# Two-set bias staging for the AdaLN modulation units: row placement, load gating and the bias add

A Trainium2 kernel in raw Bass, reviewed for correctness before it was run.

## The reference

~~~python
import jax, jax.numpy as jnp
from jax import lax
import numpy as np
D_MODEL = 2048
BATCH = 1
SEQ = 256
DEPTH = 2
CHUNK = 64
N_MIXERS = 2
POOL_WINDOWS = (2, 4, 8, 16)
N_POOL_GROUPS = len(POOL_WINDOWS)
POOL_GROUP_DIM = D_MODEL // N_POOL_GROUPS
HGRN_EXPAND = 128
HGRN_HEADS = D_MODEL // HGRN_EXPAND
HGRN_DK = HGRN_EXPAND
HGRN_DV = D_MODEL // HGRN_HEADS
D_FF = -(-8 * D_MODEL // (3 * 256)) * 256
N_MOD = 6
EPS = 1e-6
kernel_name = 'hybrid_pool_hgrn2_adaln_trunk'
def rms_norm(x, gain):
    xf = x.astype(jnp.float32)
    y = xf * lax.rsqrt(jnp.mean(xf * xf, axis=-1, keepdims=True) + EPS)
    return (y * gain.astype(jnp.float32)).astype(x.dtype)
def pool_mixer(h, w_group, chan_scale):
    B, S, D = h.shape
    hg = h.astype(jnp.float32).reshape(B, S, N_POOL_GROUPS, POOL_GROUP_DIM)
    cs = jnp.cumsum(hg, axis=1)
    pos = jnp.arange(1, S + 1, dtype=jnp.float32)
    outs = []
    for g, w in enumerate(POOL_WINDOWS):
        csg = cs[:, :, g]
        lo = jnp.concatenate([jnp.zeros((B, w, POOL_GROUP_DIM), jnp.float32), csg[:, :S - w]], axis=1)
        mean = (csg - lo) / jnp.minimum(pos, float(w))[None, :, None]
        outs.append(mean - hg[:, :, g])
    d = jnp.stack(outs, axis=2).astype(h.dtype)
    y = jnp.einsum('bsgc,gcd->bsgd', d, w_group).reshape(B, S, D)
    return y * chan_scale
def hgrn_lower_bounds(lb_params):
    p = jax.nn.softmax(lb_params.astype(jnp.float32), axis=0)
    return jnp.cumsum(p, axis=0) - p[0]
def hgrn2_mixer(h, w_in, w_out, out_norm_gain, lower_bound):
    B, S, D = h.shape
    nc = S // CHUNK
    proj = h @ w_in
    q, f_pre, v, g_out = jnp.split(proj, 4, axis=-1)
    f = lower_bound + (1.0 - lower_bound) * jax.nn.sigmoid(f_pre.astype(jnp.float32))
    log_f = jnp.log(f)
    k = 1.0 - f
    def to_chunks(t, dh):
        return t.astype(jnp.float32).reshape(B, nc, CHUNK, HGRN_HEADS, dh).transpose(1, 0, 3, 2, 4)
    qc = to_chunks(q, HGRN_DK)
    kc = to_chunks(k, HGRN_DK)
    vc = to_chunks(v, HGRN_DV)
    bc = jnp.cumsum(to_chunks(log_f, HGRN_DK), axis=3)
    mask = jnp.tril(jnp.ones((CHUNK, CHUNK), dtype=bool))
    def step(state, xs):
        q_c, k_c, v_c, b_c = xs
        diff = b_c[:, :, :, None, :] - b_c[:, :, None, :, :]
        decay = jnp.exp(jnp.where(mask[:, :, None], diff, -jnp.inf))
        scores = jnp.einsum('bhtd,bhsd,bhtsd->bhts', q_c, k_c, decay)
        o = (jnp.einsum('bhts,bhsv->bhtv', scores, v_c)
             + jnp.einsum('bhtd,bhdv->bhtv', q_c * jnp.exp(b_c), state))
        b_end = b_c[:, :, -1, :]
        state = (state * jnp.exp(b_end)[..., None]
                 + jnp.einsum('bhsd,bhsv->bhdv', k_c * jnp.exp(b_end[:, :, None, :] - b_c), v_c))
        return state, o
    state0 = jnp.zeros((B, HGRN_HEADS, HGRN_DK, HGRN_DV), jnp.float32)
    _, o = lax.scan(step, state0, (qc, kc, vc, bc))
    o = o.transpose(1, 0, 3, 2, 4).reshape(B, S, HGRN_HEADS, HGRN_DV)
    o = o * lax.rsqrt(jnp.mean(o * o, axis=-1, keepdims=True) + EPS)
    o = o.reshape(B, S, D) * out_norm_gain.astype(jnp.float32) * jax.nn.silu(g_out.astype(jnp.float32))
    return o.astype(h.dtype) @ w_out
def swiglu(h, w_in, w_out):
    a, b = jnp.split(h @ w_in, 2, axis=-1)
    return (jax.nn.silu(a) * b) @ w_out
def setup_inputs(seed: int = 0) -> dict:
    key = jax.random.key(seed)
    ks = jax.random.split(key, 16)
    n_pool = (DEPTH + 1) // 2
    n_hgrn = DEPTH // 2
    D, G = D_MODEL, POOL_GROUP_DIM
    nrm = jax.random.normal
    f32 = jnp.float32
    return {
        'x': nrm(ks[0], (BATCH, SEQ, D), f32),
        'c': nrm(ks[1], (BATCH, D), f32),
        'norm_mix_gain': 1.0 + 0.02 * nrm(ks[2], (DEPTH, D), f32),
        'norm_ffn_gain': 1.0 + 0.02 * nrm(ks[3], (DEPTH, D), f32),
        'w_ada': 0.5 * D ** -0.5 * nrm(ks[4], (DEPTH, D, N_MOD * D), f32),
        'b_ada': 0.02 * nrm(ks[5], (DEPTH, N_MOD * D), f32),
        'pool_w': G ** -0.5 * nrm(ks[6], (n_pool, N_POOL_GROUPS, G, G), f32),
        'pool_scale': 1.0 + 0.02 * nrm(ks[7], (n_pool, D), f32),
        'hgrn_w_in': D ** -0.5 * nrm(ks[8], (n_hgrn, D, 4 * D), f32),
        'hgrn_w_out': D ** -0.5 * nrm(ks[9], (n_hgrn, D, D), f32),
        'hgrn_norm_gain': 1.0 + 0.02 * nrm(ks[10], (n_hgrn, D), f32),
        'hgrn_lb': 1.0 + 0.1 * nrm(ks[11], (DEPTH, D), f32),
        'w_ffn_in': D ** -0.5 * nrm(ks[12], (DEPTH, D, 2 * D_FF), f32),
        'w_ffn_out': D_FF ** -0.5 * nrm(ks[13], (DEPTH, D_FF, D), f32),
        'final_gain': 1.0 + 0.02 * nrm(ks[14], (D,), f32),
    }
def reference(x, c, norm_mix_gain, norm_ffn_gain, w_ada, b_ada, pool_w, pool_scale,
              hgrn_w_in, hgrn_w_out, hgrn_norm_gain, hgrn_lb, w_ffn_in, w_ffn_out, final_gain):
    lower_bounds = hgrn_lower_bounds(hgrn_lb)
    cond = jax.nn.silu(c)
    for layer in range(DEPTH):
        mod = cond @ w_ada[layer] + b_ada[layer]
        sh_m, sc_m, g_m, sh_f, sc_f, g_f = jnp.split(mod[:, None, :], N_MOD, axis=-1)
        h = rms_norm(x, norm_mix_gain[layer]) * (1.0 + sc_m) + sh_m
        j = layer // N_MIXERS
        if layer % N_MIXERS == 0:
            y = pool_mixer(h, pool_w[j], pool_scale[j])
        else:
            y = hgrn2_mixer(h, hgrn_w_in[j], hgrn_w_out[j], hgrn_norm_gain[j],
                            lower_bounds[layer].astype(jnp.float32))
        x = x + g_m * y
        h = rms_norm(x, norm_ffn_gain[layer]) * (1.0 + sc_f) + sh_f
        x = x + g_f * swiglu(h, w_ffn_in[layer], w_ffn_out[layer])
    return rms_norm(x, final_gain)
_drawn_inputs = setup_inputs
def setup_inputs(seed=0):
    import zlib
    import numpy as np
    out = dict(_drawn_inputs(seed))
    spreads = {}
    factors = {'norm_mix_gain': 5.737,
     'norm_ffn_gain': 6.68,
     'pool_scale': 8.0,
     'hgrn_norm_gain': 8.0,
     'hgrn_lb': 3.54,
     'final_gain': 2.781}
    for name, (base, spread) in spreads.items():
        noise = np.random.default_rng([zlib.crc32(name.encode()), seed]).standard_normal(out[name].shape)
        drawn = base * np.exp(spread * noise) if base else spread * noise
        out[name] = __import__('jax').numpy.asarray(drawn.astype(out[name].dtype))
    for name, factor in factors.items():
        out[name] = (out[name] * factor).astype(out[name].dtype)
    return out
~~~

## The kernel before

This version passed the check below.

Parts that the change does not touch are left out, as marked.

~~~python
from contextlib import ExitStack
import numpy as np
import concourse.bass as bass
from concourse import mybir
F32 = mybir.dt.float32
F32R = mybir.dt.float32r
BF16 = mybir.dt.bfloat16
ALU = mybir.AluOpType
ACT = mybir.ActivationFunctionType
AXX = mybir.AxisListType.X
P = 128
CH = 512
EPS = 1e-6
WINDOWS = (2, 4, 8, 16)
PAD = 16
LEVELS = (64, 32, 16, 8, 4, 2, 1)
LN_FLOOR = 2.0 ** -60
class Tally:
    def __init__(self):
        self.n = {}
    def get(self, name):
        return self.n.get(name, 0)
    def tick(self, name, k=1):
        self.n[name] = self.get(name) + k
def due(step, n, first, last):
    return [k for k in range(n) if first + k * (last - first + 1) // n == step]
def build(nc, x, c, norm_mix_gain, norm_ffn_gain, w_ada, b_ada, pool_w, pool_scale, hgrn_w_in,
          hgrn_w_out, hgrn_norm_gain, hgrn_lb, w_ffn_in, w_ffn_out, final_gain, out):
    D = x.shape[2]
    TB = x.shape[1] // P
    S = TB * P
    KD = D // P
    NCH = D // CH
    F = w_ffn_out.shape[1]
    KF = F // P
    NF = F // CH
    HG = CH // P
    HALF = KD // 2
    NL = 3 + len(LEVELS)
    UW = 2 * CH
    UB = UW // P
    RAW = 4
    SPL = 4
    ADA, ADA_HEAD = 4, 16
    PE_FOLDS, PE_COLUMNS = 8, 4
    AHEAD = 4
    NA = 9
    EVAC = 5
    TURN = 6
    UPD, WUPD = 16, 7
    SUM = 3
    LEVEL_AT, EVERY, EVERY_LAST, O_AT = 8, 5, 3, 3 * KD + 3
    C_A = NCH
    C_B = C_A + 2 * NA
    C_OUT0 = C_B + 2 * NF
    C_H = C_OUT0 + NCH
    C_WOUT = C_H + 4 * NCH
    C_IN1 = C_WOUT + NCH
    C_OUT1 = C_IN1 + 2 * NF
    STEPS = [HG] * NCH + [HALF] * (4 * NA) + [KD] * (2 * (NF - NA)) + [KF] * NCH + [KD] * (5 * NCH + 2 * NF) + [KF] * NCH
    START = [sum(STEPS[:n]) for n in range(len(STEPS) + 1)]
    def pairs_through(chunk):
        return START[chunk + 1] // 2
    A0, B0, H0, W0, IN1, OUT1 = (START[n] for n in (C_A, C_B, C_H, C_WOUT, C_IN1, C_OUT1))
    OUT0 = START[C_OUT0]
    FEATURES_B = A0 + 118
    SH_M, SC_M, G_M, SH_F, SC_F, G_F = range(6)
    HEAD = [(0, SH_M, 0), (0, SC_M, 0), (0, SH_M, 1), (0, SC_M, 1), (0, G_M, 0), (0, G_M, 1), (0, SH_F, 0), (0, SC_F, 0)]
    BEHIND = [((0, SH_F, 1), A0 + 2, A0 + 50, None), ((0, SC_F, 1), A0 + 56, A0 + 106, A0 + 116),
              ((0, G_F, 0), A0 + 118, A0 + 172, None), ((1, SH_M, 0), A0 + 180, A0 + 234, None),
              ((1, SH_M, 1), A0 + 242, A0 + 296, None), ((1, SC_M, 0), A0 + 304, OUT0 + 6, None),
              ((1, SC_M, 1), OUT0 + 14, OUT0 + 68, None), ((0, G_F, 1), OUT0 + 76, OUT0 + 132, OUT0 + 144),
              ((1, SH_F, 0), H0 + 20, H0 + 62, None), ((1, SH_F, 1), H0 + 68, H0 + 110, None),
              ((1, SC_F, 0), H0 + 116, H0 + 158, None), ((1, SC_F, 1), H0 + 164, H0 + 204, None),
              ((1, G_M, 0), H0 + 210, H0 + 246, None), ((1, G_M, 1), H0 + 254, W0 + 32, W0 + 43),
              ((1, G_F, 0), OUT1 - 116, OUT1 - 60, None), ((1, G_F, 1), OUT1 + 46, OUT1 + 84, OUT1 + 110)]
    UNITS = HEAD + [b[0] for b in BEHIND]
    SPAN = {len(HEAD) + n: b[1:3] for n, b in enumerate(BEHIND)}
    TAKE = {len(HEAD) + n: b[3] or b[2] + SUM + 8 for n, b in enumerate(BEHIND)}
    UNIT = {u: n for n, u in enumerate(UNITS)}
    def folded(u):
        if u >= len(HEAD):
            return 0, KD
        return (PE_FOLDS, KD) if is_gate(u) else (0, KD - PE_COLUMNS)
    def ada_slot(n):
        head = len(HEAD) * KD
        return (n % ADA_HEAD, n // ADA_HEAD) if n < head else (n % ADA, head // ADA_HEAD + (n - head) // ADA)
    def is_gate(u):
        return UNITS[u][1] in (G_M, G_F)
    ctx = ExitStack()
    with ctx:
        def sb(name, shape, dt=F32, where=ctx):
            return where.enter_context(nc.sbuf_tensor(name, shape, dt))
        def sem(name):
            return ctx.enter_context(nc.semaphore(name))
        ones = sb("ones", [P, P])
        cols = sb("cols", [P, P])
        cond = sb("cond", [P, KD])
        mod = sb("mod", [P, 2, 2 * KD])
        gain = sb("gain", [P, KD])
        zero = sb("zero", [P, KD])
        lower = sb("lower", [P, KD])
        upper = sb("upper", [P, KD])
        ssq = sb("ssq", [P, TB, NCH])
        rstd = sb("rstd", [P, TB])
        hn = sb("hn", [P, TB, HG])
        spare = sb("spare", [P, 1])
        bias = sb("bias", [33, CH])
        FILL = 192
        sb("fill", [P, FILL], mybir.dt.uint8)
        xs = sb("xs", [P, TB, D])
        h_hi = sb("h_hi", [P, KD, S], F32R)
        h_lo = sb("h_lo", [P, KD, S], F32R)
        raw = sb("raw", [P, RAW, 2, CH])
        w_hi = sb("w_hi", [P, SPL, 2, CH], F32R)
        w_lo = sb("w_lo", [P, SPL, 2, CH], F32R)
        ada = sb("ada", [P, ADA, UW])
        acc = sb("acc", [P, UW])
        feat = sb("feat", [P, 2, 2, S])
        gate = sb("gate", [P, 2, CH])
        tok = sb("tok", [P, TB, CH])
        with ExitStack() as pooling:
            pscale = sb("pscale", [P, NCH, CH], where=pooling)
            cond_rows = sb("cond_rows", [P, PE_FOLDS, P], where=pooling)
            padded = sb("padded", [P, HG, PAD + S], where=pooling)
            win = [sb(f"win{i}", [P, HG, PAD + S], where=pooling) for i in range(2)]
            diff = sb("diff", [P, HG, S], where=pooling)
            edge = sb("edge", [P, HG, PAD], where=pooling)
            inv = sb("inv", [P, PAD], where=pooling)
            lbt = sb("lbt", [P, 4, KD], where=pooling)
            rows = sb("rows", [P, P], where=pooling)
            ada_head = sb("ada_head", [P, ADA_HEAD - ADA, UW], where=pooling)
        with ExitStack() as partial:
            part_gate = sb("part_gate", [P, NF, TB, CH], where=partial)
            part_value = sb("part_value", [P, NA, TB, CH], where=partial)
        with ExitStack() as hgrn:
            fT = sb("fT", [P, HG, S], where=hgrn)
            kT = sb("kT", [P, HG, S], where=hgrn)
            bT = sb("bT", [P, HG, S], where=hgrn)
            qT = sb("qT", [P, HG, S], where=hgrn)
            dec = sb("dec", [P, 2, HG, S], where=hgrn)
            kdec = sb("kdec", [P, 2, HG, S], where=hgrn)
            qdec = sb("qdec", [P, 2, HG, P], where=hgrn)
            sdiag = sb("sdiag", [P, HG, TB, P], where=hgrn)
            scross = sb("scross", [P, HG, P], where=hgrn)
            smask = sb("smask", [P, HG * TB, P // 2], where=hgrn)
            vt = sb("vt", [P, TB, CH], where=hgrn)
            sg = sb("sg", [P, TB, CH], where=hgrn)
            og = sb("og", [P, TB, D], where=hgrn)
            keep = sb("keep", [P, HG * S], BF16, where=hgrn)
            masks = sb("masks", [P, len(LEVELS), P // 2], where=hgrn)
        g_hi = sb("g_hi", [P, KF, S], F32R)
        g_lo = sb("g_lo", [P, KF, S], F32R)
        ident = sb("ident", [P, P])
        junk = sb("junk", [P, CH], BF16)
        sq = fT[:, :, :].rearrange("p a s -> p (a s)").rearrange("p (t n) -> p t n", t=TB)
        feat_acc = feat[:, :, :, :].rearrange("p a b s -> p (a b s)")
        fgain = ada[:, 0:2].rearrange("p a n -> p (a n)")
        prod = [ctx.enter_context(nc.psum_tensor(f"prod{i}", [P, TB, CH], F32)) for i in range(2)]
        small = [ctx.enter_context(nc.psum_tensor(f"small{i}", [P, CH], F32)) for i in range(2)]
        modp = ctx.enter_context(nc.psum_tensor("modp", [P, 2, CH], F32))
        C_GMIX, C_GFFN, C_HGAIN, C_LB = KD, 3 * KD, 5 * KD, 6 * KD
        raw_loaded = [sem(f"raw_loaded{i}") for i in range(RAW)]
        ada_loaded = [sem(f"ada_loaded{i}") for i in range(ADA_HEAD)]
        ada_free = [sem(f"ada_free{i}") for i in range(ADA_HEAD)]
        params_loaded = sem("params_loaded")
        x_loaded = sem("x_loaded")
        bias_loaded = sem("bias_loaded")
        pscale_loaded = sem("pscale_loaded")
        rows_ready = sem("rows_ready")
        fgain_loaded = sem("fgain_loaded")
        stored = sem("stored")
        consts = sem("consts")
        hgrn_consts = sem("hgrn_consts")
        w_used = sem("w_used")
        unit_reduced = sem("unit_reduced")
        small_full = [sem(f"small_full{i}") for i in range(2)]
        hi_ready = sem("hi_ready")
        unit_taken = sem("unit_taken")
        cond_ready = sem("cond_ready")
        lb_exp = sem("lb_exp")
        squared = sem("squared")
        rstd_ready = sem("rstd_ready")
        table_ready = sem("table_ready")
        ghi_ready = sem("ghi_ready")
        silu_ready = sem("silu_ready")
        log_ready = sem("log_ready")
        dec_ready = sem("dec_ready")
        osq_ready = sem("osq_ready")
        orstd_ready = sem("orstd_ready")
        lo_ready = sem("lo_ready")
        unit_summed = sem("unit_summed")
        cols_ready = sem("cols_ready")
        lb_max = sem("lb_max")
        lb_ready = sem("lb_ready")
        var_step = sem("var_step")
        var_ready = sem("var_ready")
        gain_ready = sem("gain_ready")
        tok_ready = sem("tok_ready")
        hidden_ready = sem("hidden_ready")
        h_high = sem("h_high")
        h_ready = sem("h_ready")
        pool_step = sem("pool_step")
        pscale_ready = sem("pscale_ready")
        x_updated = sem("x_updated")
        f_ready = sem("f_ready")
        fT_ready = sem("fT_ready")
        b_ready = sem("b_ready")
        arg_ready = sem("arg_ready")
        qk_ready = sem("qk_ready")
        s_masked = sem("s_masked")
        s_ready = sem("s_ready")
        ovar_step = sem("ovar_step")
        ovar_ready = sem("ovar_ready")
        og_ready = sem("og_ready")
        y_ready = sem("y_ready")
        prod_free = [sem(f"prod_free{i}") for i in range(2)]
        small_free = [sem(f"small_free{i}") for i in range(2)]
        def evacuated(eng, chunk):
            eng.wait_ge(prod_free[chunk % 2], chunk // 2 + 1)
        def multiplied(eng, chunk):
            eng.wait_ge(w_used, pairs_through(chunk))
        def ada_buffer(slot):
            return ada[:, slot] if slot < ADA else ada_head[:, slot - ADA]
        def ada_arrived(eng, n):
            slot, before = ada_slot(n)
            eng.wait_ge(ada_loaded[slot], 16 * (before + 1))
        def ada_used(eng, n):
            slot, before = ada_slot(n)
            eng.wait_ge(ada_free[slot], before + 1)
        def unit_buffer(u):
            return feat_acc if u < len(HEAD) and u % 2 else acc[:, :]
        def buffer_uses(u):
            return u - 1 if u < len(HEAD) else max(u, len(HEAD) - 1) if u > len(HEAD) else len(HEAD) - 1
        block = ctx.enter_context(nc.Block())
        @block.sync
        def _(sp):
            t = Tally()
            def load_w(src):
                n = t.get("raw")
                slot = n % RAW
                if n >= RAW:
                    sp.wait_ge(lo_ready, n - RAW + 1)
                sp.dma_start(raw[:, slot], src.rearrange("(a p) n -> p a n", p=P)).then_inc(raw_loaded[slot], 16)
                t.tick("raw")
            def load_ada():
                u, k = t.get("ada") // KD, t.get("ada") % KD
                layer, section, half = UNITS[u]
                at = section * D + half * UW
                if k == ADA:
                    if u:
                        sp.wait_ge(unit_summed, 2 * u)
                    for r in range(2):
                        sp.dma_start(bias[32 * r:32 * r + 1, :],
                                     b_ada[layer:layer + 1, at + r * CH:at + (r + 1) * CH]).then_inc(bias_loaded, 16)
                slot, before = ada_slot(t.get("ada"))
                if before:
                    sp.wait_ge(ada_free[slot], before)
                sp.dma_start(ada_buffer(slot), w_ada[layer, k * P:(k + 1) * P, at:at + UW]).then_inc(ada_loaded[slot], 16)
                t.tick("ada")
            def load_unit(first=0, last=KD):
                for _ in range(first, last):
                    load_ada()
            def load_chunk(src, at, first, n, loaded=0):
                for s in range(n):
                    if s % 2 == 0 and s >= loaded:
                        k = first + s
                        load_w(src[k * P:(k + 2) * P, at:at + CH])
                    for span in SPAN.values():
                        for _ in due(t.get("step"), KD, *span):
                            load_ada()
                    t.tick("step")
            at = 0
            for src in (c, norm_mix_gain, norm_ffn_gain, hgrn_norm_gain, hgrn_lb):
                n = src.shape[0] * KD
                sp.dma_start(rows[at:at + n, :], src.rearrange("l (k p) -> (l k) p", p=P)).then_inc(params_loaded, 16)
                at += n
            load_unit()
            for tb in range(TB):
                sp.dma_start(xs[:, tb], x[0, tb * P:(tb + 1) * P, :]).then_inc(x_loaded, 16)
            load_unit()
            load_unit()
            load_chunk(pool_w[0, 0], 0, 0, HG)
            load_chunk(pool_w[0, 1], 0, 0, HG)
            load_unit()
            load_unit()
            load_chunk(pool_w[0, 2], 0, 0, HG)
            load_chunk(pool_w[0, 3], 0, 0, HG)
            sp.dma_start(pscale[:, :, :].rearrange("p a n -> p (a n)"),
                         pool_scale[0:1, :].to_broadcast([P, D])).then_inc(pscale_loaded, 16)
            load_unit()
            load_unit()
            load_unit(0, 10)
            for s in range(0, AHEAD, 2):
                load_w(w_ffn_in[0, s * P:(s + 2) * P, 0:CH])
            load_unit(10, KD)
            for part in range(2):
                for j in range(NA):
                    for o in range(2):
                        load_chunk(w_ffn_in[0], o * F + j * CH, part * HALF, HALF, 0 if part or j or o else AHEAD)
            for j in range(NA, NF):
                for o in range(2):
                    load_chunk(w_ffn_in[0], o * F + j * CH, 0, KD)
            for n in range(NCH):
                load_chunk(w_ffn_out[0], n * CH, 0, KF)
            load_chunk(hgrn_w_in[0], D, 0, KD)
            load_chunk(hgrn_w_in[0], 0, 0, KD)
            for i in range(NCH):
                load_chunk(hgrn_w_in[0], i * CH + 2 * D, 0, KD)
                load_chunk(hgrn_w_in[0], i * CH + 3 * D, 0, KD)
                if i + 1 < NCH:
                    load_chunk(hgrn_w_in[0], i * CH + (D + CH), 0, KD)
                    load_chunk(hgrn_w_in[0], i * CH + CH, 0, KD)
            for n in range(NCH):
                load_chunk(hgrn_w_out[0], n * CH, 0, KD)
            for j in range(NF):
                for o in range(2):
                    load_chunk(w_ffn_in[1], o * F + j * CH, 0, KD)
            for n in range(NCH):
                load_chunk(w_ffn_out[1], n * CH, 0, KF)
            assert t.get("ada") == KD * len(UNITS)
            for slot in range(2):
                ada_used(sp, t.get("ada") - ADA + slot)
            sp.dma_start(fgain, final_gain.rearrange("(a n) -> a n", a=1).to_broadcast([P, D])).then_inc(fgain_loaded, 16)
            for tb in range(TB):
                sp.wait_ge(y_ready, tb + 1)
                sp.dma_start(out[0, tb * P:(tb + 1) * P, :], xs[:, tb]).then_inc(stored, 16)
            sp.wait_ge(stored, 16 * TB)
        N_CONSTS = 4 + PAD + 1
        N_HGRN_CONSTS = 4 + 2 * len(LEVELS)
        @block.gpsimd
        def _(pool):
            pool.memset(ident[:, :], 0.0).then_inc(consts, 1)
            pool.memset(ones[:, :], 1.0).then_inc(consts, 1)
            pool.memset(zero[:, :], 0.0).then_inc(consts, 1)
            pool.memset(padded[:, :, 0:PAD], 0.0).then_inc(consts, 1)
            for n in range(PAD):
                pool.memset(inv[:, n:n + 1], 1.0 / (n + 1)).then_inc(consts, 1)
            pool.wait_ge(consts, 4 + PAD)
            pool.affine_select(out=ident[:, :], in_=ident[:, :], compare_op=ALU.not_equal, fill=1.0,
                               base=0, pattern=[[-1, P]], channel_multiplier=1).then_inc(consts, 1)
            multiplied(pool, C_H - 1)
            pool.memset(keep[:, :], 1.0).then_inc(hgrn_consts, 1)
            pool.memset(masks[:, :, :], 1.0).then_inc(hgrn_consts, 1)
            pool.memset(kdec[:, :, :, :], 0.0).then_inc(hgrn_consts, 1)
            pool.wait_ge(hgrn_consts, 3)
            pool.memset(keep[:, :].rearrange("p (n c) -> p n c", c=P)[:, :, 0:1], 0.0).then_inc(hgrn_consts, 1)
            for j, h in enumerate(LEVELS):
                m = masks[:, j, :].rearrange("p (b o) -> p b o", o=h)
# ... lines 350 to 357 left out
        def _(pe):
# ... lines 359 to 414 left out
            def sum_columns(u, first, last):
                pe.wait_ge(unit_summed, 2 * (u + 1))
                a = unit_buffer(u)
                for j in range(UB):
# ... lines 419 to 426 left out
            def reduce_unit(u):
# ... lines 428 to 431 left out
                a, begun = unit_buffer(u), u < len(HEAD)
                pe.wait_ge(unit_summed, 2 * (u + 1))
                if not begun:
                    pe.wait_ge(unit_taken, u)
# ... lines 436 to 615 left out
        def _(act):
# ... lines 617 to 673 left out
            def modulate(gains, shifts, n, into=None):
                for half in range(2):
# ... lines 676 to 678 left out
                    for j in range(2):
                        k = n * HG + 2 * half + j
                        dst = feat[:, half, j] if into is None else into[:, 2 * half + j, PAD:]
                        ins = act.activation(dst, small[half][:, j * S:(j + 1) * S], ACT.Identity,
                                             bias=shifts[:, k:k + 1], scale=gains[:, k:k + 1])
                    ins.then_inc(small_free[half], 1)
                    t.tick("h")
# ... lines 686 to 701 left out
            for k in range(PE_FOLDS):
                rows_k = act.activation(cond_rows[:, k], ones[:, :], ACT.Identity, bias=zero[:, 0:1], scale=cond[:, k:k + 1])
            rows_k.then_inc(rows_ready, 1)
            t.tick("small0")
# ... lines 706 to 839 left out
            chunk(lambda k: log_forget(k, 0))
            for i in range(NCH - 1):
                for part in range(4):
                    chunk(lambda k: group_work(part * KD + k, EVERY, i))
            chunk(lambda k: group_work(k, EVERY_LAST, NCH - 1))
            chunk(lambda k: group_work(KD + k, EVERY_LAST, NCH - 1))
            for k in range(2 * KD, LEVEL_AT + EVERY_LAST * (NL - 3) + 2):
                for j in range(NL - 2):
                    if k == LEVEL_AT + EVERY_LAST * j + 1:
                        decay(j)
            ahead()
            take(C_WOUT - 1, sg[:, :, :], ACT.Silu)
            t.tick("small0", NL // 2)
            t.tick("small1", NL // 2)
            def output_features(k):
                if k == 0:
                    modulate(cols[:, C_HGAIN:C_HGAIN + KD], zero, 0)
                    modulate(cols[:, C_HGAIN:C_HGAIN + KD], zero, 1)
                if k % HG == 0 and 2 <= k // HG < NCH - 1:
                    modulate(cols[:, C_HGAIN:C_HGAIN + KD], zero, k // HG)
                if k == (NCH - 2) * HG:
                    output_squares()
                if k == (NCH - 2) * HG + 1:
                    output_root()
                if k == KD - 2:
                    modulate(cols[:, C_HGAIN:C_HGAIN + KD], zero, NCH - 1)
            for n in range(NCH):
                def in_wout(k):
                    if n == 0:
                        output_features(k)
                    if n and k == WUPD + 4:
                        square_updated(n - 1)
                chunk(in_wout, 0 if n else AHEAD)
            ahead()
            sqrt_table()
            square_updated(NCH - 1)
            root()
            for j in range(NF):
                def in_gate(k):
                    if j == 0:
                        features(k, gain, mod[:, 1, 0:KD], 6)
                    if j and k in (TURN + 3, TURN + 4):
                        take_hidden(j - 1, k - TURN - 3)
                def in_value(k):
                    if k == EVAC:
                        take(C_IN1 + 2 * j, tok[:, :, :], ACT.Silu)
                chunk(in_gate, 0 if j else AHEAD)
                chunk(in_value)
            ffn_out(1)
        @block.vector
        def _(dve):
            t = Tally()
            def lo():
                n = t.get("pair")
                r, slot = n % RAW, n % SPL
                dve.wait_ge(hi_ready, n + 1)
                dve.tensor_tensor(w_lo[:, slot], raw[:, r], w_hi[:, slot], ALU.subtract).then_inc(lo_ready, 1)
                t.tick("pair")
            def ahead():
                for _ in range(AHEAD // 2):
                    lo()
            def chunk(after=None, done=0, before=None):
                for k in range(STEPS[t.get("chunk")]):
                    if before is not None:
                        before(k)
                    if k >= done and k % 2 == 0:
                        lo()
                    if after is not None:
                        after(k)
                    for span in SPAN.values():
                        for _ in due(t.get("step"), KD, *span):
                            fold()
                    t.tick("step")
                t.tick("chunk")
            def fold():
                u = t.get("unit")
                first, last = folded(u)
                k = first + t.get("folds")
                n = u * KD + k
                slot, _ = ada_slot(n)
                a = unit_buffer(u)
                if k == first and buffer_uses(u) > 0:
                    dve.wait_ge(unit_reduced, buffer_uses(u))
                ada_arrived(dve, n)
                if k == first:
                    ins = dve.tensor_scalar(a, ada_buffer(slot), cond[:, k:k + 1], None, ALU.mult)
                else:
                    ada_used(dve, n - 1)
                    ins = dve.scalar_tensor_tensor(a, ada_buffer(slot), cond[:, k:k + 1], a, ALU.mult, ALU.add)
                ins.then_inc(ada_free[slot], 1)
                t.tick("folds")
                if k == last - 1:
                    ada_used(dve, n)
                    dve.wait_ge(bias_loaded, 32 * (u + 1))
                    for r in range(2):
                        b = a[32 * r:32 * r + 1, r * CH:(r + 1) * CH]
                        dve.tensor_tensor(b, b, bias[32 * r:32 * r + 1, :], ALU.add).then_inc(unit_summed, 1)
                    t.tick("unit")
                    t.n["folds"] = 0
            def folds(n):
                for _ in range(n):
                    fold()
            def norm_root():
                dve.wait_ge(squared, t.get("sq"))
                dve.tensor_reduce(rstd[:, :], ssq[:, :, :], AXX, ALU.add).then_inc(var_step, 1)
                t.tick("var")
                dve.wait_ge(var_step, t.get("var"))
                dve.tensor_scalar(rstd[:, :], rstd[:, :], 1.0 / D, EPS, ALU.mult, ALU.add).then_inc(var_step, 1)
                t.tick("var")
                dve.wait_ge(var_step, t.get("var"))
                dve.reciprocal(rstd[:, :], rstd[:, :]).then_inc(var_ready, 1)
                t.tick("norm")
            def gains_of(gains, branch, first, n, unit):
                dve.wait_ge(unit_taken, unit + 1)
                dve.scalar_tensor_tensor(gain[:, first:first + n], mod[:, branch, KD + first:KD + first + n], 1.0,
                                         cols[:, gains + first:gains + first + n], ALU.add, ALU.mult).then_inc(gain_ready, 1)
            def norm_prepare(gains, branch, unit):
                gains_of(gains, branch, 0, KD, unit)
                norm_root()
            def normalise(n, turned=0):
                if n == 0:
                    dve.wait_ge(rstd_ready, t.get("norm"))
                if t.get("small1") + turned:
                    dve.wait_ge(small_full[1], t.get("small1") + turned)
                if t.get("upd"):
                    dve.wait_ge(x_updated, t.get("upd"))
                for tb in range(TB):
                    ins = dve.tensor_scalar(tok[:, tb], xs[:, tb, n * CH:(n + 1) * CH], rstd[:, tb:tb + 1], None, ALU.mult)
                ins.then_inc(tok_ready, 1)
            def split_h(src, k, n):
                dve.tensor_copy(h_hi[:, k:k + n], src).then_inc(h_high, 1)
                t.tick("hh")
                dve.wait_ge(h_high, t.get("hh"))
                return dve.tensor_tensor(h_lo[:, k:k + n], src, h_hi[:, k:k + n], ALU.subtract)
            def split_feat(n):
                for half in range(2):
                    t.tick(f"small{half}")
                    dve.wait_ge(small_free[half], t.get(f"small{half}"))
                    split_h(feat[:, half], n * HG + 2 * half, 2).then_inc(h_ready, 1)
            def features(k):
                if k == 0:
                    normalise(0)
                    for n in range(2):
                        normalise(n + 1, 1)
                        split_feat(n)
                if k % HG == 0 and k // HG >= 2:
                    if k // HG + 1 < NCH:
                        normalise(k // HG + 1, 1)
                    split_feat(k // HG)
            def update(chunk_at, at, gates, unit):
                par = chunk_at % 2
                multiplied(dve, chunk_at)
                dve.wait_ge(unit_taken, unit + 1)
                if t.get("upd"):
                    dve.wait_ge(x_updated, t.get("upd"))
                t.tick("upd")
                term = gates.unsqueeze(1).to_broadcast([P, TB, CH])
                dve.tensor_tensor(tok[:, :, :], prod[par][:, :, :], term, ALU.mult).then_inc(prod_free[par], 1)
                evacuated(dve, chunk_at)
                xc = xs[:, :, at * CH:(at + 1) * CH]
                dve.tensor_tensor(xc, xc, tok[:, :, :], ALU.add).then_inc(x_updated, 1)
                t.tick("sq", TB)
            dve.wait_ge(small_full[0], 1)
            dve.tensor_copy(cols[:, :], small[0][:, 0:P]).then_inc(small_free[0], 1)
            t.tick("small0")
            dve.wait_ge(small_free[0], 1)
            lb = cols[:, C_LB:C_LB + 2 * KD].rearrange("p (l k) -> p l k", l=2)
            dve.tensor_copy(lbt[:, 2:4], lb).then_inc(cols_ready, 1)
            dve.tensor_tensor(lbt[:, 0], lb[:, 0], lb[:, 1], ALU.max).then_inc(lb_max, 1)
            dve.wait_ge(lb_max, 1)
            dve.wait_ge(cols_ready, 1)
            for l in range(2):
                dve.tensor_tensor(lbt[:, 2 + l], lbt[:, 2 + l], lbt[:, 0], ALU.subtract).then_inc(lb_max, 1)
            dve.wait_ge(lb_exp, 1)
            dve.tensor_tensor(lbt[:, 0], lbt[:, 2], lbt[:, 3], ALU.add).then_inc(lb_ready, 1)
            dve.wait_ge(lb_ready, 1)
            dve.reciprocal(lbt[:, 1], lbt[:, 0]).then_inc(lb_ready, 1)
            dve.wait_ge(lb_ready, 2)
            for l in range(2):
                dve.tensor_tensor(lbt[:, 2 + l], lbt[:, 2 + l], lbt[:, 1], ALU.mult).then_inc(lb_ready, 1)
            dve.wait_ge(lb_ready, 4)
            dve.tensor_tensor(lbt[:, 0], lbt[:, 2], lbt[:, 3], ALU.add).then_inc(lb_ready, 1)
            dve.wait_ge(lb_ready, 5)
            dve.tensor_tensor(lower[:, :], lbt[:, 0], lbt[:, 2], ALU.subtract).then_inc(lb_ready, 1)
            dve.wait_ge(lb_ready, 6)
            dve.tensor_scalar(upper[:, :], lower[:, :], -1.0, 1.0, ALU.mult, ALU.add).then_inc(lb_ready, 1)
            dve.wait_ge(cond_ready, 1)
            t.tick("sq", NCH * TB)
            def pool_group(n, w, between):
                src, span, lo_end = padded, 1, 1
                def done(ins):
                    ins.then_inc(pool_step, 1)
# ... lines 1032 to 1038 left out
                while span < w:
                    dst = win[0] if src is not win[0] else win[1]
                    done(dve.tensor_tensor(dst[:, :, lo_end:], src[:, :, lo_end:],
                                           src[:, :, lo_end - span:PAD + S - span], ALU.add))
                    src, span = dst, 2 * span
                    lo_end += span
# ... lines 1045 to 1120 left out
            def add_gate(j):
                multiplied(dve, C_B + 2 * j)
                if j:
                    dve.wait_ge(small_full[1], t.get("small1"))
                dve.tensor_tensor(tok[:, :, :], prod[0][:, :, :], part_gate[:, j], ALU.add).then_inc(prod_free[0], 1)
            def add_value(j):
                multiplied(dve, C_B + 2 * j + 1)
                pv = part_value[:, j]
                dve.tensor_tensor(pv, prod[1][:, :, :], pv, ALU.add).then_inc(prod_free[1], 1)
                dve.wait_ge(silu_ready, j + 1)
                evacuated(dve, C_B + 2 * j + 1)
# ... lines 1132 to 1174 left out
            def forget(i):
# ... lines 1176 to 1178 left out
                for hd in range(HG):
                    ins = dve.tensor_scalar(fT[:, hd], fT[:, hd], upper[:, i * HG + hd:i * HG + hd + 1],
                                            lower[:, i * HG + hd:i * HG + hd + 1], ALU.mult, ALU.add)
                ins.then_inc(fT_ready, 1)
                t.tick("bs")
                dve.wait_ge(fT_ready, t.get("bs"))
                dve.tensor_scalar(kT[:, :, :], fT[:, :, :], -1.0, 1.0, ALU.mult, ALU.add)
                dve.tensor_scalar(dec[:, 0], fT[:, :, :], LN_FLOOR, None, ALU.max).then_inc(f_ready, 1)
            def cumulate():
                t.tick("logs")
                dve.wait_ge(log_ready, t.get("logs"))
                dve.tensor_tensor_scan(bT[:, :, :].rearrange("p a s -> p (a s)"), keep[:, :],
                                       dec[:, 1].rearrange("p a s -> p (a s)"), 0.0, ALU.mult, ALU.add).then_inc(b_ready, 1)
            def exponents(j):
                d = dec[:, j % 2]
# ... lines 1194 to 1216 left out
            def scores(k):
# ... lines 1218 to 1238 left out
                dve.tensor_tensor(target, target, smask[:, :, :].rearrange("p n s -> p (n s)").rearrange("p (n h) -> p n h", h=h),
                                  ALU.add).then_inc(s_ready if k == NL - 1 else s_masked, 1)
                if k < NL - 1:
                    t.tick("sm")
            def output_norm():
# ... lines 1244 to 1247 left out
                dve.tensor_reduce(hn[:, :, :].rearrange("p a b -> p (a b)"),
                                  sq.rearrange("p a (b s) -> p (a b) s", s=P), AXX, ALU.add).then_inc(ovar_step, 1)
                t.tick("ov")
                dve.wait_ge(ovar_step, t.get("ov"))
                dve.tensor_scalar(hn[:, :, :], hn[:, :, :], 1.0 / P, EPS, ALU.mult, ALU.add).then_inc(ovar_step, 1)
                t.tick("ov")
                dve.wait_ge(ovar_step, t.get("ov"))
# ... lines 1255 to 1338 left out
_NAMES = ["x", "c", "norm_mix_gain", "norm_ffn_gain", "w_ada", "b_ada", "pool_w", "pool_scale", "hgrn_w_in",
          "hgrn_w_out", "hgrn_norm_gain", "hgrn_lb", "w_ffn_in", "w_ffn_out", "final_gain"]
def kernel(**inputs):
# ... lines 1342 to 1345 left out
    for name in _NAMES:
        a = np.ascontiguousarray(inputs[name])
        arrays[f"in_{name}"] = a
        args.append(nc.dram_tensor(f"in_{name}", a.shape, mybir.dt.from_np(a.dtype), kind="ExternalInput").ap())
    out = nc.dram_tensor("out", inputs["x"].shape, F32, kind="ExternalOutput").ap()
# ... lines 1351 to 1354 left out
~~~

## The change

The bias row of each modulation unit was staged in one pair of partitions, so the load queue had to wait until the previous unit had been summed before it could fetch the next bias. The change gives `bias` a second pair of rows, 64 and 96, and alternates the pairs by unit parity. The loads then wait only for the unit before the previous one. The bias is added at the matching partition of the accumulator, where the sum over partitions picks it up as before.

~~~diff
--- before.py
+++ after.py
@@ -104,9 +104,9 @@
         ssq = sb("ssq", [P, TB, NCH])
         rstd = sb("rstd", [P, TB])
         hn = sb("hn", [P, TB, HG])
         spare = sb("spare", [P, 1])
-        bias = sb("bias", [33, CH])
+        bias = sb("bias", [97, CH])
         FILL = 192
         sb("fill", [P, FILL], mybir.dt.uint8)
         xs = sb("xs", [P, TB, D])
         h_hi = sb("h_hi", [P, KD, S], F32R)
@@ -247,12 +247,13 @@
                 u, k = t.get("ada") // KD, t.get("ada") % KD
                 layer, section, half = UNITS[u]
                 at = section * D + half * UW
                 if k == ADA:
-                    if u:
-                        sp.wait_ge(unit_summed, 2 * u)
+                    if u > 1:
+                        sp.wait_ge(unit_summed, 2 * (u - 1))
                     for r in range(2):
-                        sp.dma_start(bias[32 * r:32 * r + 1, :],
+                        row = 64 * (u % 2) + 32 * r
+                        sp.dma_start(bias[row:row + 1, :],
                                      b_ada[layer:layer + 1, at + r * CH:at + (r + 1) * CH]).then_inc(bias_loaded, 16)
                 slot, before = ada_slot(t.get("ada"))
                 if before:
                     sp.wait_ge(ada_free[slot], before)
@@ -931,10 +932,11 @@
                 if k == last - 1:
                     ada_used(dve, n)
                     dve.wait_ge(bias_loaded, 32 * (u + 1))
                     for r in range(2):
-                        b = a[32 * r:32 * r + 1, r * CH:(r + 1) * CH]
-                        dve.tensor_tensor(b, b, bias[32 * r:32 * r + 1, :], ALU.add).then_inc(unit_summed, 1)
+                        row = 64 * (u % 2) + 32 * r
+                        b = a[row:row + 1, r * CH:(r + 1) * CH]
+                        dve.tensor_tensor(b, b, bias[row:row + 1, :], ALU.add).then_inc(unit_summed, 1)
                     t.tick("unit")
                     t.n["folds"] = 0
             def folds(n):
                 for _ in range(n):
~~~

## The check

The check is the build for the chip, then a run in the instruction-level simulator with its race detector on. The run must end, and the outputs must be finite and agree with the reference within bounds. The ways it can end:

A. it passes
B. a data race: two accesses to the same memory (SBUF, PSUM or DRAM) that nothing orders, a PSUM bank conflict among them
C. a semaphore race: a wait that different increments can meet, or an increment or clear that is not ordered with a wait and can change what the wait sees
D. deadlock or hang: instructions wait on each other for ever, whether the build finds the cycle, the simulator stops, or the run times out
E. NaN or inf turns up in an output or on the way
F. wrong values: finite, but they differ from the reference by more than the check allows
G. a read of memory that was never written or still holds another tile's data, or an access out of bounds
H. the build refuses the kernel: no space, an operand or instruction that the hardware rules do not allow, or a check of the builder such as low-precision accumulation
I. the chip stops the program with an error

## The review, before the run

**Row reuse (write after read).** Unit u writes rows `64 * (u % 2) + 32 * r`, last read by unit u-2. SP waits `unit_summed >= 2 * (u - 1)`, which counts both adds of units 0 to u-2. Units 0 and 1 write fresh rows without a wait. Safe.

**Parity on both sides.** SP derives u from `t.get("ada") // KD`. DVE uses `t.get("unit")`, read before the tick. The sequences are the same, so the rows agree.

**Operands.** The add runs on one partition starting at 0, 32, 64 or 96. Both inputs and the output share that start, so there is no quadrant mismatch. `bias` with 97 rows covers row 96. It costs the same 2 KiB per partition as 33 rows, so space is unchanged.

**Values.** The accumulator is reduced over all partitions, judging by the `sum_columns` and `reduce_unit` code that is shown. Moving the bias to partition 64 or 96 should leave the sum intact. Column ranges are unchanged.

**Accumulator ordering.** `ada_used(dve, n)` still precedes the add. PE still waits `unit_summed >= 2 * (u + 1)`, with two increments per unit. Safe.

**Deadlock.** The new wait is strictly weaker than the old one, and no new wait was added. Safe.

**`bias_loaded`, the place that deserves the least trust.** It is one semaphore. Each unit adds 32 from two DMAs, and DVE waits `bias_loaded >= 32 * (u + 1)`.

Before the change, unit u's DMAs were issued only after `unit_summed >= 2 * u`. DVE reaches that only after passing its bias wait for unit u-1. So at most one unit's pair was in flight, and 32 * (u + 1) could only mean that every pair up to u had landed.

Now take units 0 and 1:
- SP issues bias 0 at k = 4 of unit 0, then the remaining weight loads and x.
- It then loads weights 0 to 3 of unit 1. These wait only on `ada_free` of slots 0 to 3 reaching 1, which is folds 0 to 3 of unit 0.
- At k = 4, `if u > 1` is false, so both bias 1 DMAs are issued at once.
- DVE performs its `bias_loaded >= 32` wait only after fold 11 of unit 0 (`KD - PE_COLUMNS` is 12).

Nothing orders the issue of bias 1 after that wait, and SP never waits on `bias_loaded`. Four DMAs of 16 increments each may therefore be outstanding against a threshold of 32. One bias 0 row plus one bias 1 row meets it, and so do two bias 1 rows. DVE would then read row 0 or 32 before it is written.

Later units do not close the gap. Unit 2 waits `unit_summed >= 2`, so unit 1's pair may still be pending against the threshold of 64. Behind the head, with four weight slots, SP is held by fold 15 of unit u-1. The `bias_loaded` wait comes after that fold in DVE's program.

Being on the same SP queue does not help. The Trainium skill's "DMA: Bandwidth & Descriptors" page says completion is not FIFO per issuing engine. It also says two in-flight DMAs sharing a semaphore can satisfy a wait early, and advises one semaphore per in-flight slot. The kernel follows this elsewhere, with `raw_loaded[slot]` and `ada_loaded[slot]`.

In likely timing the early bias lands long before it is needed, so the numbers would probably be right. A detector that reasons about ordering should still report the wait. The same hole could instead be reported as a data race on `bias`, or be missed if the model treats the queue as ordered. Two semaphores by parity, each waited at `32 * (u // 2 + 1)`, would close it.

Chances: A 13%, B 7%, C 75%, D 1%, E 1%, F 1%, G 1%, H 1%, I 0%.

Forecast: C

## The result

The version failed with a semaphore race.

~~~text
SemaphoreRace: DVE (I-15761) waits for semaphore $138 bias_loaded >= 32, which can be met by SP (I-61) (incremented it to 16), SP (I-62) (incremented it to 32) and also by SP (I-85) (incremented it to 48), SP (I-86) (incremented it to 64): on hardware the wait may pass after either.
~~~

## The repair

A later version passed the same check. Against the failing version:

~~~diff
--- before.py
+++ after.py
@@ -159,19 +159,19 @@
         prod = [ctx.enter_context(nc.psum_tensor(f"prod{i}", [P, TB, CH], F32)) for i in range(2)]
         small = [ctx.enter_context(nc.psum_tensor(f"small{i}", [P, CH], F32)) for i in range(2)]
         modp = ctx.enter_context(nc.psum_tensor("modp", [P, 2, CH], F32))
         C_GMIX, C_GFFN, C_HGAIN, C_LB = KD, 3 * KD, 5 * KD, 6 * KD
         raw_loaded = [sem(f"raw_loaded{i}") for i in range(RAW)]
         ada_loaded = [sem(f"ada_loaded{i}") for i in range(ADA_HEAD)]
         ada_free = [sem(f"ada_free{i}") for i in range(ADA_HEAD)]
         params_loaded = sem("params_loaded")
         x_loaded = sem("x_loaded")
-        bias_loaded = sem("bias_loaded")
+        bias_loaded = [sem(f"bias_loaded{i}") for i in range(2)]
         pscale_loaded = sem("pscale_loaded")
         rows_ready = sem("rows_ready")
         fgain_loaded = sem("fgain_loaded")
         stored = sem("stored")
         consts = sem("consts")
         hgrn_consts = sem("hgrn_consts")
         w_used = sem("w_used")
         unit_reduced = sem("unit_reduced")
         small_full = [sem(f"small_full{i}") for i in range(2)]
@@ -247,19 +247,19 @@
                 u, k = t.get("ada") // KD, t.get("ada") % KD
                 layer, section, half = UNITS[u]
                 at = section * D + half * UW
                 if k == ADA:
                     if u > 1:
                         sp.wait_ge(unit_summed, 2 * (u - 1))
                     for r in range(2):
                         row = 64 * (u % 2) + 32 * r
                         sp.dma_start(bias[row:row + 1, :],
-                                     b_ada[layer:layer + 1, at + r * CH:at + (r + 1) * CH]).then_inc(bias_loaded, 16)
+                                     b_ada[layer:layer + 1, at + r * CH:at + (r + 1) * CH]).then_inc(bias_loaded[u % 2], 16)
                 slot, before = ada_slot(t.get("ada"))
                 if before:
                     sp.wait_ge(ada_free[slot], before)
                 sp.dma_start(ada_buffer(slot), w_ada[layer, k * P:(k + 1) * P, at:at + UW]).then_inc(ada_loaded[slot], 16)
                 t.tick("ada")
             def load_unit(first=0, last=KD):
                 for _ in range(first, last):
                     load_ada()
             def load_chunk(src, at, first, n, loaded=0):
@@ -925,19 +925,19 @@
                 if k == first:
                     ins = dve.tensor_scalar(a, ada_buffer(slot), cond[:, k:k + 1], None, ALU.mult)
                 else:
                     ada_used(dve, n - 1)
                     ins = dve.scalar_tensor_tensor(a, ada_buffer(slot), cond[:, k:k + 1], a, ALU.mult, ALU.add)
                 ins.then_inc(ada_free[slot], 1)
                 t.tick("folds")
                 if k == last - 1:
                     ada_used(dve, n)
-                    dve.wait_ge(bias_loaded, 32 * (u + 1))
+                    dve.wait_ge(bias_loaded[u % 2], 32 * (u // 2 + 1))
                     for r in range(2):
                         row = 64 * (u % 2) + 32 * r
                         b = a[row:row + 1, r * CH:(r + 1) * CH]
                         dve.tensor_tensor(b, b, bias[row:row + 1, :], ALU.add).then_inc(unit_summed, 1)
                     t.tick("unit")
                     t.n["folds"] = 0
             def folds(n):
                 for _ in range(n):
                     fold()
~~~

## Why

**The fault.** `bias_loaded` is one semaphore. Each unit adds 32 to it from two `sp.dma_start(bias[row:row + 1, :], ...)` calls of 16 each. DVE waits `dve.wait_ge(bias_loaded, 32 * (u + 1))`. Since SP never waits on `bias_loaded`, that total means "the pairs of units 0 to u have landed" only if no later pair can be in flight when the wait is tested.

The old line `sp.wait_ge(unit_summed, 2 * u)` guaranteed this. `unit_summed` reaches 2u only after DVE has passed its bias wait for unit u-1, so unit u's DMAs could not start earlier. The change relaxed it to `if u > 1: sp.wait_ge(unit_summed, 2 * (u - 1))`. That protects the rows, which now alternate by parity. It no longer protects the count.

**How the message arises.** A threshold of 32 equals `32 * (u + 1)` only for u = 0, so the reported wait is unit 0's. The SP numbers can be counted out from I-62, the second DMA of unit 0's bias, with each wait taking one number:
- unit 0, k = 4 to 15: 12 loads with no wait, I-63 to I-74;
- the two loads of `xs`: I-75 and I-76;
- unit 1, k = 0 to 3: a wait on `ada_free` and a load each, I-77 to I-84;
- unit 1's bias pair: I-85 and I-86, as the message has it.

The only waits before I-85 in that stretch ask for the first release of slots 0 to 3, that is folds 0 to 3 of unit 0. DVE reaches its bias wait after fold 11. SP may therefore issue I-85 and I-86 before DVE tests for 32. Four DMAs may then be outstanding, and any 32 of their 64 increments satisfy the wait. The tool says so: "on hardware the wait may pass after either."

**The repair.** Three edits act together:
- `bias_loaded = [sem(f"bias_loaded{i}") for i in range(2)]` makes one semaphore per row pair.
- `.then_inc(bias_loaded[u % 2], 16)` sends each unit's increments to its own semaphore.
- `dve.wait_ge(bias_loaded[u % 2], 32 * (u // 2 + 1))` counts only the units of that parity.

The next unit to increment the same semaphore after u is u+2. Its DMAs wait `unit_summed >= 2 * (u + 1)`, and those increments come from adds that follow unit u's bias wait in DVE's program. Each threshold now has exactly one set of increments that can meet it. This cures the ordering rather than quieting the detector, and the relaxed load gate stays. Nothing in the repair is unrelated; the row arithmetic and the SP gate are untouched.

**Not settled.** The tool printed one wait. By the same reasoning some later units of the head were exposed too. Unit 2's pair needs only `unit_summed >= 2`, so it can reach 96 before unit 1's wait for 64 is tested. No message shows this. Putting back `2 * u` in the SP gate should also remove the race, at the price of the overlap; with the new rows this was not run.

## On a chip

It could do harm: the Trainium skill's page "DMA: Bandwidth & Descriptors" says that two DMAs in flight on one semaphore can let a wait pass early, and that completion is not in order per issuing engine. DVE could then add a row not yet written for units 0 and 1, or the bias of unit u-2 later in the head. No chip run is shown, and by the code SP issues unit 0's bias well before DVE's twelfth fold, so wrong numbers would probably be rare.

## The review in hindsight

The review forecast the right letter and the right wait. The deciding step was to ask what the old `sp.wait_ge(unit_summed, 2 * u)` protected besides the rows. It also kept one pair of increments in flight, which the weaker gate gave up. Tracing units 0 and 1 through `ada_free` then showed SP held only by fold 3, with DVE's wait after fold 11.

One detail is inexact. The review says that behind the head "SP is held by fold 15 of unit u-1". By the weight slots alone, that holds from unit 9 on. For unit 8, the first one behind the head, `ada_slot` gives slots 0 to 3, whose previous users are k = 0 to 3 of unit 7. There the weight slots hold SP only to fold 3 of unit 7. The review also leaves out the `lo_ready` waits of `load_w`, which `load_chunk` interleaves with the loads behind the head. Unit 8's bias pair is issued at step A0 + 14, after a wait for `lo_ready >= 12`. In DVE's `chunk` that increment comes at step A0 + 6, after the first fold of unit 8 at A0 + 2 and so after unit 7's bias wait. The later spans are spaced so that the same holds, so by the printed code the units behind the head do not look exposed. The forecast rests on units 0 and 1 and does not change.

## What to carry to other kernels

When a buffer gains a second slot and the producer's gate is relaxed to match, check the arrival semaphore as well as the bytes. A gate may have been keeping its increments apart, and a running total on one semaphore is sound only while no later DMA can add to it before the wait, unless that DMA is issued only after a wait for the increments being counted. Give each in-flight slot its own semaphore, with a threshold that counts that slot's own uses. Then check that the next increment of the same semaphore is ordered after the wait.
